# Hidden-state combinations reloaded from DRAM in two halves, with the ScalarE rounding pass paced per half

A Trainium2 kernel in raw Bass, reviewed for correctness before it was run.

## The reference

~~~python
import jax, jax.numpy as jnp
from jax import lax
import numpy as np
D_MODEL = 1024
BATCH = 1
SEQ = 1024
DEPTH = 1
MIX_WIDTH = D_MODEL
ATTN_WIDTH = MIX_WIDTH // 2
RET_WIDTH = MIX_WIDTH - ATTN_WIDTH
HEAD_DIM = 64
N_Q_HEADS = ATTN_WIDTH // HEAD_DIM
N_KV_HEADS = 2
GQA_GROUP = N_Q_HEADS // N_KV_HEADS
WINDOW = 128
BLOCK = 128
RET_HEADS = 4
RET_DK = RET_WIDTH // RET_HEADS
RET_DV = RET_WIDTH // RET_HEADS
CHUNK = 128
D_FF = 4 * D_MODEL
EPS = 1e-6
NEG_INF = -1e30
IN_SPLITS = (ATTN_WIDTH, N_KV_HEADS * HEAD_DIM, N_KV_HEADS * HEAD_DIM, RET_HEADS * RET_DK, RET_HEADS * RET_DK, RET_HEADS * RET_DV, RET_WIDTH)
IN_WIDTH = ATTN_WIDTH + 2 * N_KV_HEADS * HEAD_DIM + 2 * RET_HEADS * RET_DK + RET_HEADS * RET_DV + RET_WIDTH
kernel_name = 'hybrid_swa_sink_retention_adaln_block'
def rms_norm(x, gain):
    xf = x.astype(jnp.float32)
    y = xf * lax.rsqrt(jnp.mean(xf * xf, axis=-1, keepdims=True) + EPS)
    return (y * gain.astype(jnp.float32)).astype(x.dtype)
def alibi_slopes(n):
    return jnp.exp2(-8.0 * jnp.arange(1, n + 1, dtype=jnp.float32) / n)
def with_previous_block(t):
    prev = jnp.concatenate([jnp.zeros_like(t[:, :1]), t[:, :-1]], axis=1)
    return jnp.concatenate([prev, t], axis=2)
def sliding_window_sink_attention(q, k, v, q_gain, k_gain, sinks):
    b, s = q.shape[0], q.shape[1]
    nb = s // BLOCK
    q = rms_norm(q, q_gain).reshape(b, nb, BLOCK, N_KV_HEADS, GQA_GROUP, HEAD_DIM)
    k = with_previous_block(rms_norm(k, k_gain).reshape(b, nb, BLOCK, N_KV_HEADS, HEAD_DIM))
    v = with_previous_block(v.reshape(b, nb, BLOCK, N_KV_HEADS, HEAD_DIM))
    scores = jnp.einsum('bnqkgd,bnskd->bnkgqs', q, k, preferred_element_type=jnp.float32) * (HEAD_DIM ** -0.5)
    q_pos = jnp.arange(BLOCK)[:, None]
    k_pos = jnp.arange(2 * BLOCK)[None, :]
    dist = q_pos + BLOCK - k_pos
    valid = (dist >= 0) & (dist < WINDOW)
    valid = valid[None] & ((jnp.arange(nb)[:, None, None] > 0) | (k_pos[None] >= BLOCK))
    bias = -alibi_slopes(N_Q_HEADS)[:, None, None] * dist.astype(jnp.float32)
    scores = scores + bias.reshape(N_KV_HEADS, GQA_GROUP, BLOCK, 2 * BLOCK)
    scores = jnp.where(valid[None, :, None, None], scores, NEG_INF)
    sink = jnp.broadcast_to(sinks.astype(jnp.float32).reshape(N_KV_HEADS, GQA_GROUP, 1, 1), scores.shape[:-1] + (1,))
    probs = jax.nn.softmax(jnp.concatenate([scores, sink], axis=-1), axis=-1)[..., :-1]
    out = jnp.einsum('bnkgqs,bnskd->bnqkgd', probs.astype(v.dtype), v)
    return out.reshape(b, s, ATTN_WIDTH)
def multiscale_retention(q, k, v, g, norm_gain):
    b, s = q.shape[0], q.shape[1]
    nc = s // CHUNK
    f32 = jnp.float32
    qc = q.astype(f32).reshape(b, nc, CHUNK, RET_HEADS, RET_DK)
    kc = k.astype(f32).reshape(b, nc, CHUNK, RET_HEADS, RET_DK) * (RET_DK ** -0.5)
    vc = v.astype(f32).reshape(b, nc, CHUNK, RET_HEADS, RET_DV)
    log_gamma = jnp.log1p(-jnp.exp2(-5.0 - jnp.arange(RET_HEADS, dtype=f32)))
    idx = jnp.arange(CHUNK, dtype=f32)
    rel = idx[:, None] - idx[None, :]
    decay_in = jnp.where(rel >= 0, jnp.exp(log_gamma[:, None, None] * jnp.maximum(rel, 0.0)), 0.0)
    q_decay = jnp.exp(log_gamma[None, :] * (idx[:, None] + 1.0))
    k_decay = jnp.exp(log_gamma[None, :] * (CHUNK - 1.0 - idx[:, None]))
    chunk_decay = jnp.exp(log_gamma * CHUNK)
    inner = jnp.einsum('bnihd,bnjhd->bnhij', qc, kc) * decay_in
    o_inner = jnp.einsum('bnhij,bnjhe->bnihe', inner, vc)
    kv = jnp.einsum('bnjhd,bnjhe->bnhde', kc * k_decay[:, :, None], vc)
    def step(state, kv_n):
        return chunk_decay[None, :, None, None] * state + kv_n, state
    _, prev = lax.scan(step, jnp.zeros((b, RET_HEADS, RET_DK, RET_DV), f32), jnp.moveaxis(kv, 1, 0))
    prev = jnp.moveaxis(prev, 0, 1)
    o_cross = jnp.einsum('bnihd,bnhde->bnihe', qc, prev) * q_decay[:, :, None]
    o = (o_inner + o_cross).reshape(b, s, RET_HEADS, RET_DV)
    mu = jnp.mean(o, axis=-1, keepdims=True)
    var = jnp.mean(jnp.square(o - mu), axis=-1, keepdims=True)
    o = ((o - mu) * lax.rsqrt(var + EPS)).reshape(b, s, RET_WIDTH) * norm_gain.astype(f32)
    return (jax.nn.silu(g.astype(f32)) * o).astype(q.dtype)
def hybrid_layer(x, c_act, norm1_g, norm2_g, w_ada, b_ada, w_in, q_norm_g, k_norm_g, sinks, ret_norm_g, w_out, w_mlp1, w_mlp2):
    b, s = x.shape[0], x.shape[1]
    ada = (c_act @ w_ada + b_ada)[:, None, :]
    shift1, scale1, gate1, shift2, scale2, gate2 = jnp.split(ada, 6, axis=-1)
    h = rms_norm(x, norm1_g) * (1.0 + scale1) + shift1
    proj = h @ w_in
    offsets = np.cumsum(IN_SPLITS)[:-1].tolist()
    aq, ak, av, rq, rk, rv, rg = jnp.split(proj, offsets, axis=-1)
    attn = sliding_window_sink_attention(
        aq.reshape(b, s, N_Q_HEADS, HEAD_DIM),
        ak.reshape(b, s, N_KV_HEADS, HEAD_DIM),
        av.reshape(b, s, N_KV_HEADS, HEAD_DIM),
        q_norm_g, k_norm_g, sinks)
    ret = multiscale_retention(
        rq.reshape(b, s, RET_HEADS, RET_DK),
        rk.reshape(b, s, RET_HEADS, RET_DK),
        rv.reshape(b, s, RET_HEADS, RET_DV),
        rg, ret_norm_g)
    mixed = jnp.concatenate([attn.astype(x.dtype), ret.astype(x.dtype)], axis=-1) @ w_out
    x = x + gate1 * mixed
    h = rms_norm(x, norm2_g) * (1.0 + scale2) + shift2
    x = x + gate2 * (jnp.square(jax.nn.relu(h @ w_mlp1)) @ w_mlp2)
    return x
def setup_inputs(seed: int = 0) -> dict:
    key = jax.random.key(seed)
    ks = jax.random.split(key, 14)
    f32 = jnp.float32
    def normal(k, shape, scale):
        return jax.random.normal(k, shape, f32) * scale
    return {
        'x': normal(ks[0], (BATCH, SEQ, D_MODEL), 1.0),
        'c': normal(ks[1], (BATCH, D_MODEL), 1.0),
        'norm1_g': 1.0 + normal(ks[2], (DEPTH, D_MODEL), 0.05),
        'norm2_g': 1.0 + normal(ks[3], (DEPTH, D_MODEL), 0.05),
        'w_ada': normal(ks[4], (DEPTH, D_MODEL, 6 * D_MODEL), 0.5 * D_MODEL ** -0.5),
        'b_ada': normal(ks[5], (DEPTH, 6 * D_MODEL), 0.02),
        'w_in': normal(ks[6], (DEPTH, D_MODEL, IN_WIDTH), D_MODEL ** -0.5),
        'q_norm_g': 1.0 + normal(ks[7], (DEPTH, HEAD_DIM), 0.05),
        'k_norm_g': 1.0 + normal(ks[8], (DEPTH, HEAD_DIM), 0.05),
        'sinks': normal(ks[9], (DEPTH, N_Q_HEADS), 0.5),
        'ret_norm_g': 1.0 + normal(ks[10], (DEPTH, RET_WIDTH), 0.05),
        'w_out': normal(ks[11], (DEPTH, MIX_WIDTH, D_MODEL), MIX_WIDTH ** -0.5),
        'w_mlp1': normal(ks[12], (DEPTH, D_MODEL, D_FF), D_MODEL ** -0.5),
        'w_mlp2': normal(ks[13], (DEPTH, D_FF, D_MODEL), D_FF ** -0.5),
    }
def reference(x, c, norm1_g, norm2_g, w_ada, b_ada, w_in, q_norm_g, k_norm_g, sinks, ret_norm_g, w_out, w_mlp1, w_mlp2):
    c_act = jax.nn.silu(c)
    for layer in range(DEPTH):
        x = hybrid_layer(x, c_act, norm1_g[layer], norm2_g[layer], w_ada[layer], b_ada[layer], w_in[layer],
                         q_norm_g[layer], k_norm_g[layer], sinks[layer], ret_norm_g[layer], w_out[layer],
                         w_mlp1[layer], w_mlp2[layer])
    return x
_drawn_inputs = setup_inputs
def setup_inputs(seed=0):
    import zlib
    import numpy as np
    out = dict(_drawn_inputs(seed))
    spreads = {}
    factors = {'norm1_g': 3.787,
     'q_norm_g': 8.0,
     'k_norm_g': 8.0,
     'sinks': 200.0,
     'ret_norm_g': 7.364,
     'norm2_g': 8.0}
    for name, (base, spread) in spreads.items():
        noise = np.random.default_rng([zlib.crc32(name.encode()), seed]).standard_normal(out[name].shape)
        drawn = base * np.exp(spread * noise) if base else spread * noise
        out[name] = __import__('jax').numpy.asarray(drawn.astype(out[name].dtype))
    for name, factor in factors.items():
        out[name] = (out[name] * factor).astype(out[name].dtype)
    return out
~~~

## The kernel before

This version passed the check below.

Parts that the change does not touch are left out, as marked.

~~~python
from contextlib import ExitStack
import concourse.bass as bass
from concourse import mybir
F32 = mybir.dt.float32
F32R = mybir.dt.float32r
ALU = mybir.AluOpType
ACT = mybir.ActivationFunctionType
AX_X = mybir.AxisListType.X
P = 128
D = 1024
S = 1024
KT = D // P
NB = S // P
HALF = 512
HEAD = 64
NQ, NKV = 8, 2
GQA = NQ // NKV
RH = 4
FF = 4 * D
EPS = 1e-6
IN_W = 2816
TK, TV, TQ, RQ, RK, RG, RV = 0, 1, 2, 6, 10, 14, 18
N_PROJ = IN_W // P
N_OUT = D // P
XS = 4
HK = KT // 2
PAIRS = 16
CHUNK_PAIRS = 4
CHUNKS = PAIRS // CHUNK_PAIRS
T_A = N_PROJ
T_B = T_A + N_OUT
T_M = T_B + N_OUT
SLOPES = [2.0 ** (-8.0 * (h + 1) / NQ) for h in range(NQ)]
MASKED = 1e33
B11, B21, T2, T1, T3, B22, NT4 = range(7)
A11, A12, S2, S1, S3, S4, A22 = range(7)
AHEAD = 3
def up_order(p):
    return (S3, S1, S2, S4, A22) if p == 1 else (S1, S3, S2, S4, A22)
SEQUENCE = [(_p, _i) for _p in range(AHEAD) for _i in (A11, A12)]
# ... lines 41 to 45 left out
PRODUCT = {_wi: _n + 1 for _n, _wi in enumerate(SEQUENCE)}
SPLITS = [(0, A11), (0, A12), (0, S1), (0, S2), (0, S4), (0, S3), (0, A22)]
# ... lines 48 to 54 left out
SPLIT = {_wi: _n + 1 for _n, _wi in enumerate(SPLITS)}
UP_COPIES = [("e1", 0), ("e1", 1), ("e5", 0), ("e2", 0), ("e5", 1), ("e2", 1), ("e1", 2)]
UP_SUMS = [("e25", 0), ("c22", 0), ("c11", 1), ("c11", 0), ("c12", 0), ("e25", 1), ("c22", 1), ("c21", 0), ("c12", 1),
           ("c21", 1), ("c11", 2)]
SQUARES = [("b22", 0), ("b11", 0), ("b12", 0), ("b21", 0), ("b22", 1), ("b11", 1), ("b12", 1)]
# ... lines 60 to 65 left out
def count(table, name, p):
    return table.index((name, p)) + 1
def sum_order(w):
    return (S1, S2, S4, S3) if w == 0 else (S3, S1, S2, S4) if w == 1 else (S1, S3, S2, S4)
FIRST_LOADS = (B11, B21, T1, T2, T3, B22, NT4)
STORED = (B11, B22, T1, T2, T3, B21, NT4)
C_ID, C_BLK, C_DIST, C_DEC, C_QDEC, C_KDEC = 0, 128, 256, 512, 1024, 1536
C_CHUNK = 1540
C_SLOPE = 1544
C_W = 1552
# ... lines 76 to 93 left out
def hybrid_layer(nc, x, c, norm1_g, norm2_g, w_ada, b_ada, w_in, q_norm_g, k_norm_g, sinks,
                 ret_norm_g, w_out, w_mlp1, w_mlp2, consts, x_spill, out):
    ctx = ExitStack()
    with ctx:
        KB = 1024
        BASE = 16512
        ACTS, REG, WTS, TMPB, TMP = BASE, BASE + 64 * KB, BASE + 160 * KB, BASE + 184 * KB, BASE + 200 * KB
# ... lines 101 to 106 left out
        CMB = {B11: (ACTS, ACTS + 8 * KB), B22: (ACTS + 16 * KB, ACTS + 24 * KB), B21: (ACTS + 32 * KB, ACTS + 40 * KB),
# ... lines 108 to 115 left out
        RAW = [[[WTS + (4 * o + 2 * l) * KB for l in range(2)] for o in range(2)],
# ... lines 117 to 141 left out
        ADA_ROWS = [ACTS + 16 * KB, ACTS + 24 * KB, ACTS + 48 * KB, ACTS + 56 * KB, REG + 16 * KB, REG + 24 * KB, REG + 32 * KB,
# ... lines 143 to 178 left out
        OST = [TMPB + 4 * m * KB for m in range(4)] + [WTS, WTS + 4 * KB, ACTS, ACTS + 4 * KB]
        ost = [at(f"ost{m}", [NB, P], OST[m]) for m in range(KT)]
        ps = ctx.enter_context(nc.psum_tensor("ps", [P, 8, HALF], F32))
# ... lines 182 to 185 left out
        HALVES = [slice(0, HALF), slice(HALF, S)]
# ... lines 187 to 192 left out
        def sem(name):
            return ctx.enter_context(nc.semaphore(name))
# ... lines 195 to 239 left out
        s_stb11, s_stb22, s_stt, s_stb21 = (sem("b11_stored"), sem("b22_stored"), sem("hidden_sums_stored"), sem("b21_stored"))
        s_cl = [sem(f"combination_loaded_{i}") for i in range(7)]
        s_ch, s_clo, s_evd = sem("combination_hi"), sem("combination_split"), sem("down_product_added")
        s_ftr, s_ost = sem("final_transposed"), sem("out_staged")
# ... lines 244 to 259 left out
        h_spill = nc.dram_tensor("h_spill", (CHUNKS, 7, P, CHUNK_PAIRS, HALF), F32, kind="Internal").ap()
# ... lines 261 to 279 left out
        def up_bank(p, name):
            banks = ((0, 1, 7, 6), (4, 5, 1, 5))[p] if p < 2 else ((2, 3, 6, 1), (0, 7, 4, 5))[p % 2]
            return ps[:, banks["XWVY".index(name)], :]
        def down_bank(w, name):
            return ps[:, ((2, 3, 6), (1, 7, 0))[w % 2]["XWZ".index(name)], :]
        TURN_BANK, LAST_BANK = 4, 2
        def n_e1(p):
# ... lines 287 to 299 left out
        def n_c21(p):
            return count(UP_SUMS, "c21", p)
        def n_b11(p):
            return count(SQUARES, "b11", p)
        def n_b22(p):
            return count(SQUARES, "b22", p)
        def n_b12(p):
            return count(SQUARES, "b12", p)
        def n_b21(p):
            return count(SQUARES, "b21", p)
        ST_B22, ST_T1, ST_T2, ST_T3, ST_B21, ST_NT4 = 2, 3, 4, 5, 6, 7
        def loads_of(q):
            return FIRST_LOADS if q == 0 else tuple(range(7))
        def piece(q, i, part):
            return 14 * q + 2 * loads_of(q).index(i) + part + 1
        def halves_of(part):
            return slice(2 * part, 2 * part + 2)
        DOWN = (("X", True, 0, 0), ("W", True, 0, 0), ("X", False, 0, 1), ("Z", True, 1, 1), ("X", False, 1, 1),
                ("Z", False, 0, 1), ("X", False, 1, 0))
        ACC1 = 0
        NU = NB * NKV
        T_ATT = TQ + GQA
        ADA_OPS = 2
        ADA_TURN = {KT * (j + 1) // ADA_OPS + 1: j for j in range(4)}
        assert max(ADA_TURN) < RV and NU == N_PROJ - T_ATT
        OUT_A = [(0, 0), (1, 0), (0, 1), (1, 1)] + [(m, half) for m in range(2, N_OUT) for half in range(2)]
        NORM2_UNITS = {N_OUT + 1: 1, N_OUT + 2: 1, N_OUT + 3: 1, N_OUT + 4: 1, N_OUT + 5: 1, N_OUT + 6: 1, N_OUT + 7: 2}
        assert sum(NORM2_UNITS.values()) == KT
        EARLY_HI = {4: [(0, A11), (0, A12)], 5: [(0, S1)], 6: [(0, S2)], 7: [(0, S4)], 8: [(0, S3), (0, A22)],
                    10: [(1, A11)], 12: [(1, A12)]}
        EARLY_LO = {b + 1: splits for b, splits in EARLY_HI.items()}
        def n_sqa(u):
            return u + 1 - (u + 1) // KT
        @block.sync
        def _(sp):
            sp.dma_start(vrow[V_C:V_C + KT, :], c.rearrange("b (t p) -> (b t) p", p=P)).then_inc(s_c, 16)
            sp.dma_start(cst[:, 0:C_BLK], consts[:, 0:C_BLK]).then_inc(s_id, 16)
            for n in range(NB):
                if n >= XS:
                    sp.wait_ge(s_xtp, n - XS + 1)
                    sp.wait_ge(s_ssq, n - XS + 1)
                sp.dma_start(xin[:, n % XS, :], x[0, n * P:(n + 1) * P, :]).then_inc(s_xin[n], 16)
            w_in_k = w_in[0].rearrange("(k p) n -> p k n", p=P)
            w_in_q = w_in[0][:, 0:NQ * HEAD].rearrange("(k p) (g n) -> p k g n", p=P, g=NKV)
            w_out_q = w_out[0][0:NQ * HEAD, :].rearrange("(g k d) n -> g d k n", g=NKV, k=GQA)
            w_out_r = w_out[0][NQ * HEAD:, :].rearrange("(k p) n -> p k n", p=P)
            w1_k = w_mlp1[0].rearrange("(k p) n -> p k n", p=P)
            w2_k = w_mlp2[0].rearrange("(k p) n -> p k n", p=P)
            def load(slot, src, ks=KT):
                sp.dma_start(w_raw[:, slot, 0:ks, :], src).then_inc(s_raw[slot], 16)
            w_ada_k = w_ada[0].rearrange("(b p) n -> p b n", p=P)
            def load_rows(k):
                for j in range(2):
                    sp.dma_start(ada_rows[k][:, :, j, :], w_ada_k[:, :, j * D + k * P:j * D + (k + 1) * P]).then_inc(s_rows[k], 16)
            def load_pair(w):
                if w < PAIRS:
                    q, j = divmod(w, CHUNK_PAIRS)
                    rows, cols = 0, ((KT * q + j) * P, (KT * q + HK + j) * P)
                else:
                    q, j = divmod(w - PAIRS, CHUNK_PAIRS)
                    rows, cols = KT * q, (2 * j * P, (2 * j + 1) * P)
                w_k = w1_k if w < PAIRS else w2_k
                for o in range(2):
                    for l in range(2):
                        sp.dma_start(raw_of(w)[o][l][:, :, :],
                                     w_k[:, rows + HK * l:rows + HK * (l + 1), cols[o]:cols[o] + P]).then_inc(s_rawm[w % 2], 16)
            load_rows(0)
            for t in range(T_M):
                wait(sp, s_wlo, t - 1)
                if TQ <= t < TQ + GQA:
                    for g in range(NKV):
                        col = (t - TQ) * HEAD
                        sp.dma_start(w_raw[:, t % 2, :, g * HEAD:(g + 1) * HEAD],
                                     w_in_q[:, :, g, col:col + HEAD]).then_inc(s_raw[t % 2], 16)
                elif t < N_PROJ:
                    col = NQ * HEAD + t * P if t < TQ else (t + RH) * P if RG <= t < RV else (
                        t - RH) * P if t >= RV else t * P
                    load(t % 2, w_in_k[:, :, col:col + P])
                elif t < T_B:
                    for g in range(NKV):
                        sp.dma_start(w_raw[g * HEAD:(g + 1) * HEAD, t % 2, 0:HK, :],
                                     w_out_q[g][:, :, tokens(t - T_A)]).then_inc(s_raw[t % 2], 16)
                else:
                    load(t % 2, w_out_r[:, :, tokens(t - T_B)], HK)
                if t == 1:
                    for k in range(1, KT - 1):
                        load_rows(k)
                    sp.wait_ge(s_xtp, NB)
                    sp.wait_ge(s_ssq, NB)
                    load_rows(KT - 1)
                    sp.dma_start(cst[:, C_BLK:], consts[:, C_BLK:]).then_inc(s_cst, 16)
                if t == T_B + 2:
                    sp.wait_ge(s_mma, 2 * N_OUT)
                    sp.wait_ge(s_rt, NB)
                    sp.wait_ge(s_inn, NB)
                    sp.wait_ge(s_qd, NB - 1)
                    load_pair(0)
            sp.wait_ge(s_wlo, T_M)
            load_pair(1)
            def store(p, sem_done, dst, src):
                q, j = divmod(p, CHUNK_PAIRS)
                sp.dma_start(h_spill[q, dst, :, j, :].rearrange("i p n -> p i n"), stage[:, src, :]).then_inc(sem_done, 16)
            def store_b11(p):
                sp.wait_ge(s_sq, n_b11(p))
                store(p, s_stb11, slice(0, 1), slice(p % 2, p % 2 + 1))
            def store_b22(p):
                sp.wait_ge(s_sq, n_b22(p))
                store(p, s_stb22, slice(1, 2), slice(ST_B22, ST_B22 + 1))
            def store_sums(p):
                sp.wait_ge(s_tt, 4 * p + 3)
                store(p, s_stt, slice(2, 5), slice(ST_T1, ST_T3 + 1))
            def store_b21(p):
                sp.wait_ge(s_tt, 4 * p + 4)
                store(p, s_stb21, slice(5, 7), slice(ST_B21, ST_NT4 + 1))
            def load_combination(q, i, dst):
                sp.dma_start(dst[:, :, :], h_spill[q, STORED.index(i)]).then_inc(s_cl[i], 16)
            def load_in_place(q, i):
                sp.wait_ge(s_pd, PRODUCT[PAIRS - 1 + CHUNK_PAIRS * q, i])
                load_combination(q, i, cmb_f[i])
            def hidden_stored(q):
                for s in (s_stb11, s_stb22, s_stt, s_stb21):
                    sp.wait_ge(s, 16 * CHUNK_PAIRS * (q + 1))
            for p in range(PAIRS):
                sp.wait_ge(s_wlm, SPLIT[p, A22])
                if p == 1:
                    sp.wait_ge(s_s, 4 * p + 4)
                load_pair(p + 2)
                if p:
                    store_sums(p - 1)
                    store_b21(p - 1)
                if p == 0:
                    store_b22(0)
                    store_b11(0)
                    continue
                if p == 1:
                    store_b22(1)
                    store_b11(1)
                    continue
                if p == 2:
                    store_b11(2)
                if p + 1 < PAIRS:
                    store_b11(p + 1)
                    if p == PAIRS - 2:
                        hidden_stored(0)
                        load_in_place(0, B11)
                        load_in_place(0, B21)
                    store_b22(p)
            for i in FIRST_LOADS[2:]:
                load_in_place(0, i)
            for w in range(PAIRS, 2 * PAIRS):
                q, pp = divmod(w - PAIRS, CHUNK_PAIRS)
                if w + 2 < 2 * PAIRS:
                    sp.wait_ge(s_wlm, SPLIT[w, A22])
                    load_pair(w + 2)
                if w == PAIRS + 1:
                    store_b22(PAIRS - 1)
                    store_sums(PAIRS - 1)
                    store_b21(PAIRS - 1)
                if pp == 1 and q + 1 < CHUNKS:
                    hidden_stored(q + 1 if q else CHUNKS - 1)
                    if q:
                        sp.wait_ge(s_clo, piece(q, B21, 1))
                    load_combination(q + 1, B11, early[0])
                    load_combination(q + 1, B21, early[1])
                if pp == CHUNK_PAIRS - 1 and q + 1 < CHUNKS:
                    for i in (T2, T1, T3, B22, NT4):
                        load_in_place(q + 1, i)
            for i in range(4):
                sp.wait_ge(s_ost, KT - 1 + i)
                m, half = ((6, 0), (7, 1), (6, 1), (7, 0))[i]
                blocks = slice(half * NB // 2, (half + 1) * NB // 2)
                sp.dma_start(out_t[:, blocks, tokens(m)], ost[m][:, blocks, :]).then_inc(s_last, 16)
            sp.wait_ge(s_last, 64)
        @block.gpsimd
        def _(pool):
            pool.dma_start(vrow[V_BADA:V_BADA + 48, :], b_ada.rearrange("l (t p) -> (l t) p", p=P)).then_inc(s_vrow, 16)
            pool.dma_start(vrow[V_N1:V_N1 + KT, :], norm1_g.rearrange("l (t p) -> (l t) p", p=P)).then_inc(s_vrow, 16)
            pool.dma_start(vrow[V_N2:V_N2 + KT, :], norm2_g.rearrange("l (t p) -> (l t) p", p=P)).then_inc(s_vrow, 16)
            pool.dma_start(vrow[V_RET:V_RET + RH, :], ret_norm_g.rearrange("l (t p) -> (l t) p", p=P)).then_inc(s_vrow, 16)
            for row, g in ((V_QG, q_norm_g), (V_KG, k_norm_g)):
                for half in range(2):
                    pool.dma_start(vrow[row:row + 1, half * HEAD:(half + 1) * HEAD], g).then_inc(s_vrow, 16)
            pool.dma_start(sink[:, :], sinks[0].partition_broadcast(P)).then_inc(s_sink, 16)
            pool.wait_ge(s_vec, 1)
            pool.tensor_scalar(qg8[:, :], vec[:, V_QG:V_QG + 1], HEAD ** -0.5, vec[:, V_KG:V_KG + 1], ALU.mult,
                               ALU.mult).then_inc(s_vec, 1)
            pool.wait_ge(s_sink, 16)
            pool.tensor_scalar(nsink[:, :], sink[:, :], -1.0, None, ALU.mult).then_inc(s_vec, 1)
            def load_ada2(u):
                j, k = divmod(u, KT)
                if u >= 2:
                    pool.wait_ge(s_acc, ACC1 + u - 1)
                pool.dma_start(wada2[:, u % 2, :],
                               w_ada[0, k * P:(k + 1) * P, (2 + j) * D:(3 + j) * D]).then_inc(s_wada2[u % 2], 16)
            pool.wait_ge(s_adap, KT)
            pool.wait_ge(s_ssq, NB)
            pool.wait_ge(s_xt, NB)
            for u in range(4 * KT):
                load_ada2(u)
                if 2 <= u < KT + 2:
                    pool.dma_start(x_spill[u - 2], xt[:, u - 2, :]).then_inc(s_spill, 16)
            def back(m):
                pool.dma_start(x1t[:, m, :], x_spill[m]).then_inc(s_back[m], 16)
            pool.wait_ge(s_spill, 16 * KT)
            pool.wait_ge(s_acc, ACC1 + 4 * KT)
            back(0)
            back(1)
            pool.wait_ge(s_sc, NB)
            back(2)
            pool.wait_ge(s_pv, NB)
            back(3)
            def q_decayed(n):
                wait(pool, s_o, n)
                pool.tensor_tensor(qd[:, :, :], proj[:, RQ:RQ + RH, tokens(n)],
                                   cst[:, C_QDEC:C_QDEC + RH * P].rearrange("p (h n) -> p h n", h=RH),
                                   ALU.mult).then_inc(s_qd, 1)
            pool.wait_ge(s_evp, RQ + RH)
            for m in range(4, KT):
                pool.wait_ge(s_amix, HK + m - 3)
                back(m)
            pool.wait_ge(s_pt, NB)
            for n in range(1, NB):
                q_decayed(n)
            def weight_sum(w, i):
                (a11, a12), (a21, _) = raw_of(w)
                out, (s1, s2) = wm_f[:, blocks_of(i), :], (wm_f[:, blocks_of(s), :] for s in (S1, S2))
                slot_free(pool, w, i)
                if i == sum_order(w)[0]:
                    raw_loaded(pool, w)
                if i == S1:
                    pool.tensor_tensor(out, a21[:, :, :], raw_of(w)[1][1][:, :, :], ALU.add).then_inc(s_s, 1)
                elif i == S2:
                    pool.wait_ge(s_s, 4 * w + sum_order(w).index(S1) + 1)
                    pool.tensor_tensor(out, s1, a11[:, :, :], ALU.subtract).then_inc(s_s, 1)
                elif i == S4:
                    pool.wait_ge(s_s, 4 * w + sum_order(w).index(S2) + 1)
                    pool.tensor_tensor(out, a12[:, :, :], s2, ALU.subtract).then_inc(s_s, 1)
                else:
# ... lines 538 to 945 left out
        def _(act):
# ... lines 947 to 1075 left out
                wait(act, s_o, n)
                wait(act, s_kv, n)
                act.activation(flat(rvn[:, :, :]), ps[:, 3, :], ACT.Copy).then_inc(s_rvn, 1)
            def ret_hi(n):
                act.wait_ge(s_rvl, n + 1)
                act.activation(act_hi[:, HK:, tokens(n)], rvl[:, :, :], ACT.Copy).then_inc(s_rhi, 1)
            def ret_norm(n):
                act.wait_ge(s_var, n + 1)
                act.activation(rsd[:, :], mv[:, :, 1], ACT.Sqrt, bias=eps[:, :]).then_inc(s_rsd, 1)
                act.wait_ge(s_nmr, n + 1)
                wait(act, s_ot, n)
                for h in range(RH):
                    on = act.activation(onr[:, h, :], ps[:, 5, tokens(h)], ACT.Identity,
                                        bias=nmr[:, h:h + 1], scale=rri[:, h:h + 1])
                on.then_inc(s_on, 1)
            probs_copy(NB - 1)
            split_next(T_A)
            attn_store(NB - 1)
            attn_hi(1)
            ret_v(0)
            for n in range(1, NB + 1):
                if 1 < n < N_OUT - 1 or n == NB:
                    split_next(T_A + n)
                if n >= 2:
                    ret_hi(n - 2)
                if n < NB:
                    ret_v(n)
                if n == N_OUT - 1:
                    act.wait_ge(s_in, NB)
                    act.wait_ge(s_qd, NB - 1)
                    split_next(T_A + n)
                ret_norm(n - 1)
                if n == 1:
                    split_next(T_A + n)
            def norm2_sd(half):
                act.wait_ge(s_ss2, half + 1)
                act.activation(sd2[:, half, :], ps[:, 7, 0:HK], ACT.Sqrt, bias=eps[:, :], scale=1.0 / D).then_inc(s_sd2, 1)
            def weight_hi(w, i):
                out = hi_of(w, i)
                if i in (A11, A12, A22):
                    raw_loaded(act, w)
                    slot_free(act, w, i)
                    o, l = ((0, 0), (0, 1), (1, 1))[(A11, A12, A22).index(i)]
                    act.activation(out, raw_of(w)[o][l][:, :, :], ACT.Copy).then_inc(s_whm, 1)
                else:
                    act.wait_ge(s_s, 4 * w + sum_order(w).index(i) + 1)
                    act.activation(out, wm_f[:, blocks_of(i), :], ACT.Copy).then_inc(s_whm, 1)
            unit = [0]
            def shifted(dst):
                half, k = divmod(unit[0], KT)
                return act.activation(dst, ht2[:, unit[0] % 2, :], ACT.Identity, bias=ada[:, 3 * KT + k:3 * KT + k + 1])
            def norm2_first():
                k = unit[0]
                act.wait_ge(s_h2, unit[0] + 1)
                shifted(cmb_f[T2 if k < HK else NT4][:, k % HK, :])
                shifted(cmb_hi[B11 if k < HK else B21][:, k % HK, :]).then_inc(s_f2, 1)
                unit[0] += 1
            def norm2_second():
                k = unit[0] - KT
                act.wait_ge(s_h2, unit[0] + 1)
                if k < HK:
                    shifted(cmb_f[T3][:, k, :]).then_inc(s_f2, 1)
                else:
                    shifted(cmb_f[B22][:, k - HK, :])
                    shifted(cmb_hi[B22][:, k - HK, :]).then_inc(s_f2, 1)
                unit[0] += 1
            def sums_hi(n, i, part):
                act.wait_ge(s_tf, n)
                if i in (T2, NT4):
                    act.wait_ge(s_pd, PRODUCT[1 if i == T2 else 2, A12])
                h = halves_of(part)
                act.activation(cmb_hi[i][:, h, :], cmb_f[i][:, h, :], ACT.Copy).then_inc(s_th, 1)
            for b in range(2 * N_OUT):
                half, m = divmod(b, N_OUT)
                if b < N_OUT - 2:
                    split_next(T_B + b + 1)
                if b == 2:
                    ret_hi(NB - 1)
                if b == N_OUT:
                    norm2_sd(0)
                act.wait_ge(s_evb, b + 1)
                if b == N_OUT + 1:
                    act.wait_ge(s_ss2, 1)
                elif b >= 2:
                    act.wait_ge(s_sqa, n_sqa(b - 2))
                act.activation(sq2[:, b % 2, :], x1t[:, m, HALVES[half]], ACT.Square).then_inc(s_sq2, 1)
                for w, i in EARLY_HI.get(b, ()):
                    weight_hi(w, i)
                for n in range(NORM2_UNITS.get(b, 0)):
                    if (b, n) == (2 * N_OUT - 1, 1):
                        norm2_sd(1)
                    norm2_first()
            weight_hi(2, A11)
            weight_hi(2, A12)
            def e1(p):
                act.wait_ge(s_pd, PRODUCT[p, A11])
                if p == 0:
                    act.wait_ge(s_ss2, 2)
                if p >= 2:
                    act.wait_ge(s_tt, 4 * (p - 2) + 1)
                    act.wait_ge(s_stb11, 16 * p)
                act.activation(stage[:, p % 2, :], up_bank(p, "X"), ACT.Copy).then_inc(s_ec, 1)
            def e5(p):
                act.wait_ge(s_pd, PRODUCT[p, S1])
                if p:
                    act.wait_ge(s_tt, 4 * (p - 1) + 3)
                    act.wait_ge(s_stb22, 16 * p)
                act.activation(stage[:, ST_B22, :], up_bank(p, "V"), ACT.Copy).then_inc(s_ec, 1)
            def e2(p):
                act.wait_ge(s_cd, n_e25(p))
                if p:
                    act.wait_ge(s_tt, 4 * (p - 1) + 4)
                    act.wait_ge(s_stb21, 16 * p)
                act.activation(stage[:, ST_B21, :], up_bank(p, "X"), ACT.Copy).then_inc(s_ec, 1)
            def combination_hi(q, i):
                act.wait_ge(s_cl[i], 16 * (q + 1))
                src = early[(B11, B21).index(i)] if q and i in (B11, B21) else cmb_f[i]
                act.wait_ge(s_pd, PRODUCT[PAIRS - 1 + CHUNK_PAIRS * q, i])
                for part in range(2):
                    act.activation(cmb_hi[i][:, halves_of(part), :], src[:, halves_of(part), :], ACT.Copy).then_inc(s_ch, 1)
            for _ in range(3):
                norm2_second()
            sums_hi(1, T1, 0)
            norm2_second()
            e1(0)
            norm2_second()
            sums_hi(2, T1, 1)
            norm2_second()
            sums_hi(3, T3, 0)
            norm2_second()
            norm2_second()
            sums_hi(5, T3, 1)
            e1(1)
            sums_hi(4, T2, 0)
            sums_hi(6, T2, 1)
            e5(0)
            sums_hi(7, NT4, 0)
            sums_hi(8, NT4, 1)
            e2(0)
            for p in range(PAIRS):
                if p >= 2:
                    weight_hi(p, A22)
                    if p == 2:
                        e1(2)
                    if p + 1 < PAIRS:
                        e1(p + 1)
                if p:
                    e5(p)
                if p and p + 1 < PAIRS:
                    weight_hi(p + 2, A11)
                    weight_hi(p + 2, A12)
                weight_hi(p + 1, S3)
                weight_hi(p + 1, S1)
                if p == 0:
                    weight_hi(1, A22)
                else:
                    e2(p)
                if p == PAIRS - 1:
                    combination_hi(0, T1)
                weight_hi(p + 1, S2)
                if p == PAIRS - 1:
                    combination_hi(0, T2)
                weight_hi(p + 1, S4)
                if p == PAIRS - 2:
                    combination_hi(0, B11)
                    combination_hi(0, B21)
            def stage_out(m):
                act.wait_ge(s_ftr, 2 * m + 2)
                if m == 4:
                    act.wait_ge(s_wlm, SPLIT[2 * PAIRS - 1, A22])
                act.activation(ost[m][:, :, :].rearrange("p (h b) n -> p h (b n)", h=2),
                               ps[:, TURN_BANK:TURN_BANK + 2, :], ACT.Copy).then_inc(s_ost, 1)
            for w in range(PAIRS, 2 * PAIRS):
                q, pp = divmod(w - PAIRS, CHUNK_PAIRS)
                more, ends = w + 1 < 2 * PAIRS, pp == CHUNK_PAIRS - 1 and q + 1 < CHUNKS
                weight_hi(w, A22)
                if pp == 0:
                    combination_hi(q, T3)
                if more:
                    weight_hi(w + 1, A11)
                if pp == 0:
                    combination_hi(q, B22)
                if ends:
                    combination_hi(q + 1, B11)
                if more:
                    weight_hi(w + 1, A12)
                if pp == 0:
                    combination_hi(q, NT4)
                if ends:
                    combination_hi(q + 1, B21)
                if q == CHUNKS - 1 and pp:
                    stage_out(2 * pp - 2)
                if more:
                    weight_hi(w + 1, S3)
                if ends:
                    combination_hi(q + 1, T2)
                if more:
                    weight_hi(w + 1, S1)
                if q == CHUNKS - 1 and pp:
                    stage_out(2 * pp - 1)
                if more:
                    weight_hi(w + 1, S2)
                if ends:
                    combination_hi(q + 1, T1)
                if more:
                    weight_hi(w + 1, S4)
            for i, (m, half, bank) in enumerate(((6, 0, TURN_BANK), (7, 1, TURN_BANK + 1), (6, 1, LAST_BANK),
                                                  (7, 0, LAST_BANK + 1))):
                act.wait_ge(s_ftr, 2 * (KT - 2) + i + 1)
                act.activation(flat(ost[m][:, half * NB // 2:(half + 1) * NB // 2, :]), ps[:, bank, :],
                               ACT.Copy).then_inc(s_ost, 1)
        @block.vector
        def _(dve):
            own = [0]
            def link(ins):
                own[0] += 1
                ins.then_inc(s_dve, 1)
                dve.wait_ge(s_dve, own[0])
            def split_lo(t, slot):
                ks = k_tiles(t)
                dve.wait_ge(s_whi, t + 1)
                if t >= T_B:
                    m = t - T_B
                    dve.tensor_tensor(wo_lo[:, m, :, :], w_raw[:, slot, 0:ks, :], wo_hi[:, m, :, :].bitcast(F32),
                                      ALU.subtract).then_inc(s_wlo, 1)
                    return
                if t == 2:
                    dve.tensor_tensor(we_lo[:, 0, :, :], w_raw[:, 0, :, :], we_hi[:, 0, :, :].bitcast(F32),
                                      ALU.subtract).then_inc(s_wlo, 1)
                    return
                dve.tensor_tensor(w_lo[:, slot, 0:ks, :], w_raw[:, slot, 0:ks, :], w_hi[:, slot, 0:ks, :].bitcast(F32),
                                  ALU.subtract).then_inc(s_wlo, 1)
            def split_next(t):
                split_lo(t + 1, (t + 1) % 2)
            link(dve.memset(eps[:, :], EPS))
# ... lines 1311 to 1335 left out
            def ada_vector(j, bank, turned):
                dst = ada[:, j * KT:(j + 1) * KT]
                dve.wait_ge(s_adat, turned)
                dve.tensor_reduce(dst, ps[:, bank:bank + 2, :].rearrange("p b (m r) -> p (b m) r", r=P), AX_X,
                                  ALU.add).then_inc(s_adar, 1)
                dve.wait_ge(s_adar, turned)
                bias = vec[:, V_BADA + j * KT:V_BADA + (j + 1) * KT]
                if j in (1, 4):
                    gain, a = (V_N1, a1) if j == 1 else (V_N2, a2)
                    link(dve.scalar_tensor_tensor(out=dst, in0=dst, scalar=1.0, in1=bias, op0=ALU.add, op1=ALU.add))
                    link(dve.tensor_tensor(a[:, :], dst, vec[:, gain:gain + KT], ALU.mult))
                else:
                    link(dve.tensor_tensor(dst, dst, bias, ALU.add))
            dve.wait_ge(s_vec, 3)
            def modulation(k):
# ... lines 1351 to 1553 left out
            def weight_lo(w, i):
                dve.wait_ge(s_whm, SPLIT[w, i])
                if i in (A11, A12, A22):
                    o, l = ((0, 0), (0, 1), (1, 1))[(A11, A12, A22).index(i)]
                    src = raw_of(w)[o][l][:, :, :]
                else:
                    dve.wait_ge(s_s, 4 * w + sum_order(w).index({S1: S2, S2: S4}.get(i, i)) + 1)
                    src = wm_f[:, blocks_of(i), :]
                dve.tensor_tensor(lo_of(w, i), src, hi_of(w, i).bitcast(F32), ALU.subtract).then_inc(s_wlm, 1)
# ... lines 1563 to 1578 left out
            def norm2_lo(n):
                dve.wait_ge(s_f2, 2 * n + 2)
                i, h = (B11 if n < 2 else B21), halves_of(n % 2)
                dve.tensor_tensor(cmb_lo[i][:, h, :], cmb_f[T2 if n < 2 else NT4][:, h, :], cmb_hi[i][:, h, :].bitcast(F32),
                                  ALU.subtract).then_inc(s_act2, 1)
# ... lines 1584 to 1587 left out
            for b in range(2 * N_OUT):
# ... lines 1589 to 1602 left out
                for _ in range(NORM2_UNITS.get(b, 0)):
                    norm2_unit()
            def sums_f(i, part):
                h = halves_of(part)
                t1, t2, t3, b22, nt4 = (cmb_f[c][:, h, :] for c in (T1, T2, T3, B22, NT4))
                if i == T1:
                    dve.wait_ge(s_f2, KT + 2 * part + 2)
                    dve.tensor_tensor(t1, t3, t2, ALU.subtract).then_inc(s_tf, 1)
                elif i == T3:
                    dve.wait_ge(s_f2, KT + HK + 2 * part + 2)
                    dve.tensor_tensor(t3, b22, t3, ALU.subtract).then_inc(s_tf, 1)
                elif i == T2:
                    dve.wait_ge(s_tf, 2 * part + 3)
                    dve.tensor_tensor(t2, t3, t2, ALU.add).then_inc(s_tf, 1)
                else:
                    dve.wait_ge(s_tf, 2 * part + 4)
                    dve.tensor_tensor(nt4, nt4, t2, ALU.subtract).then_inc(s_tf, 1)
            def sums_lo(n, i, part):
                wait(dve, s_th, n)
                h = halves_of(part)
                dve.tensor_tensor(cmb_lo[i][:, h, :], cmb_f[i][:, h, :], cmb_hi[i][:, h, :].bitcast(F32),
                                  ALU.subtract).then_inc(s_tl, 1)
# ... lines 1625 to 1654 left out
            def last_sum(p):
# ... lines 1656 to 1658 left out
                dve.tensor_tensor(stage[:, ST_NT4, :], stage[:, ST_B21, :], stage[:, ST_T2, :], ALU.subtract).then_inc(s_tt, 1)
            def combination_lo(q, i, part):
                dve.wait_ge(s_ch, piece(q, i, part))
                src = early[(B11, B21).index(i)] if q and i in (B11, B21) else cmb_f[i]
                h = halves_of(part)
                dve.tensor_tensor(cmb_lo[i][:, h, :], src[:, h, :], cmb_hi[i][:, h, :].bitcast(F32),
                                  ALU.subtract).then_inc(s_clo, 1)
# ... lines 1666 to 1853 left out
_INS = ["x", "c", "norm1_g", "norm2_g", "w_ada", "b_ada", "w_in", "q_norm_g", "k_norm_g", "sinks", "ret_norm_g",
        "w_out", "w_mlp1", "w_mlp2"]
def kernel(**inputs):
# ... lines 1857 to 1861 left out
    for name in _INS:
        a = np.ascontiguousarray(inputs[name])
        arrays[f"in_{name}_dram"] = a
        args.append(nc.dram_tensor(f"in_{name}_dram", a.shape, mybir.dt.from_np(a.dtype), kind="ExternalInput").ap())
    arrays["shape_constants"] = shape_constants()
    args.append(nc.dram_tensor("shape_constants", (P, C_W), F32, kind="ExternalInput").ap())
    args.append(nc.dram_tensor("x_spill", (KT, P, S), F32, kind="Internal").ap())
    args.append(nc.dram_tensor("out_0_dram", (1, S, D), F32, kind="ExternalOutput").ap())
# ... lines 1870 to 1873 left out
~~~

## The change

Each hidden-state combination comes back from `h_spill` as one 1 MiB DMA, and ScalarE cannot start rounding it into `cmb_hi` until all of it has arrived. The change issues the load as two half transfers along the block axis. ScalarE waits for the first half, rounds it, then waits for the second. The first activation can then overlap the second half's transfer, which shortens the path to the first down-projection products of each chunk.

~~~diff
--- before.py
+++ after.py
@@ -411,9 +411,11 @@
             def store_b21(p):
                 sp.wait_ge(s_tt, 4 * p + 4)
                 store(p, s_stb21, slice(5, 7), slice(ST_B21, ST_NT4 + 1))
             def load_combination(q, i, dst):
-                sp.dma_start(dst[:, :, :], h_spill[q, STORED.index(i)]).then_inc(s_cl[i], 16)
+                for part in range(2):
+                    h = halves_of(part)
+                    sp.dma_start(dst[:, h, :], h_spill[q, STORED.index(i), :, h, :]).then_inc(s_cl[i], 16)
             def load_in_place(q, i):
                 sp.wait_ge(s_pd, PRODUCT[PAIRS - 1 + CHUNK_PAIRS * q, i])
                 load_combination(q, i, cmb_f[i])
             def hidden_stored(q):
@@ -1187,12 +1189,12 @@
                     act.wait_ge(s_tt, 4 * (p - 1) + 4)
                     act.wait_ge(s_stb21, 16 * p)
                 act.activation(stage[:, ST_B21, :], up_bank(p, "X"), ACT.Copy).then_inc(s_ec, 1)
             def combination_hi(q, i):
-                act.wait_ge(s_cl[i], 16 * (q + 1))
                 src = early[(B11, B21).index(i)] if q and i in (B11, B21) else cmb_f[i]
                 act.wait_ge(s_pd, PRODUCT[PAIRS - 1 + CHUNK_PAIRS * q, i])
                 for part in range(2):
+                    act.wait_ge(s_cl[i], 16 * (2 * q + part + 1))
                     act.activation(cmb_hi[i][:, halves_of(part), :], src[:, halves_of(part), :], ACT.Copy).then_inc(s_ch, 1)
             for _ in range(3):
                 norm2_second()
             sums_hi(1, T1, 0)
~~~

## The check

The check is the build for the chip, then a run in the instruction-level simulator with its race detector on. The run must end, and the outputs must be finite and agree with the reference within bounds. The ways it can end:

A. it passes
B. a data race: two accesses to the same memory (SBUF, PSUM or DRAM) that nothing orders, a PSUM bank conflict among them
C. a semaphore race: a wait that different increments can meet, or an increment or clear that is not ordered with a wait and can change what the wait sees
D. deadlock or hang: instructions wait on each other for ever, whether the build finds the cycle, the simulator stops, or the run times out
E. NaN or inf turns up in an output or on the way
F. wrong values: finite, but they differ from the reference by more than the check allows
G. a read of memory that was never written or still holds another tile's data, or an access out of bounds
H. the build refuses the kernel: no space, an operand or instruction that the hardware rules do not allow, or a check of the builder such as low-precision accumulation
I. the chip stops the program with an error

## The review, before the run

**Semaphore `s_cl[i]` (highest risk).** `load_combination` now issues two DMAs back to back from SP, with no wait between them. Both end in `.then_inc(s_cl[i], 16)`. Chunk q therefore takes the count from 32q to 32q+32.

The consumer waits `act.wait_ge(s_cl[i], 16 * (2 * q + part + 1))`. For q = 0 the values are 16 and then 32; for q = 3 they are 112 and 128. The totals match over all four chunks, so no wait is starved.

The part 1 wait needs every increment issued so far, so it is sound. The part 0 wait asks for 16 while 32 are in flight. Nothing says that those 16 come from the first DMA.

The Trainium skill's "DMA: Bandwidth & Descriptors" says that a DMA's 16 is a sum of separate engine completions. It adds that two in-flight DMAs on one semaphore can satisfy the lower threshold before the first has landed, and that the same issuing queue gives no completion order.

Each half is 128 partitions by 4 KiB, so all 16 engines take part. Eight engines finishing both halves give 16 while the other eight have not delivered part 0. That leaves 64 partitions of `src[:, 0:2, :]` old when the activation reads them. If a DMA's increment is instead taken as one step of 16, the second DMA alone can still meet the wait.

**Whether something else orders it.** The other wait in `combination_hi` is `act.wait_ge(s_pd, PRODUCT[...])`. SP waits on that same count before an in-place load, so it orders the buffer's release and not the data's arrival. No later SP instruction separates the two halves. The first exposure is `load_in_place(0, B11)` at `p == PAIRS - 2`, read by `combination_hi(0, B11)`.

**How the rest of the kernel treats shared DMA semaphores.**
- `s_xin[n]`, `s_back[m]` and `s_rows[k]` are one per transfer or group.
- `s_id` and `s_cst` are separate for two parts of one tensor.
- `s_last` is waited only at its total of 64.
- `s_stb11` takes many stores, but `e1(p)` waits `16 * p` before store p can exist, so its partial counts are ordered.

The visible code has no precedent for a wait on part of a set of concurrent DMAs.

**Across chunks.** In-place loads for q+1 wait for the last product of chunk q that used `i`, which follows the rounding of both halves. Early loads for q ≥ 1 wait `s_clo` at `piece(q, B21, 1)`. The early load during q = 0 follows `s_wlm` at `SPLIT[PAIRS + 1, A22]`. ScalarE reaches that split after both `combination_hi(0, B11)` and `combination_hi(0, B21)`. Increments of different chunks do not mix.

**Deadlock.** The `s_pd` wait now comes before the `s_cl` wait. Both were already required on the same engine and no instruction between them signals anyone, so the reorder adds no cycle.

**Shapes and bounds.** `halves_of` gives 0:2 and 2:4. The source `h_spill[q, STORED.index(i), :, h, :]` is [128, 2, 512], and the destination half matches. The two halves cover the tile exactly. dtype stays F32 on both sides.

**Store before load.** `hidden_stored(q)` still waits for the complete stores of the chunk before any half is read.

**Downstream.** `s_ch` still gets two increments per combination, so `piece(q, i, part)` holds. VectorE reads the same half after ScalarE, so it inherits the weak ordering of part 0. PSUM is not touched.

**Numerics.** If the data arrives in time, values are bit-identical. A stale read would be finite old data, but the race detector should object before outputs are compared.

The least trustworthy place is the part 0 wait on `s_cl[i]`. The main alternatives are a detector that treats one queue's DMAs as completing in order, or one that reports the unordered read of `src` instead of the ambiguous wait.

Chances: A 11%, B 9%, C 75%, D 1%, E 0.5%, F 2%, G 0.5%, H 0.5%, I 0.5%.

Forecast: C

## The result

The version failed with a semaphore race.

~~~text
SemaphoreRace: Activation (I-8080) waits for semaphore $236 combination_loaded_0 >= 16, which can be met by SP (I-508) (incremented it to 16) and also by SP (I-509) (incremented it to 32): on hardware the wait may pass after either.
~~~

## The repair

A later version passed the same check. Against the failing version:

~~~diff
--- before.py
+++ after.py
@@ -232,19 +232,19 @@
         s_ones = sem("ones_set")
         s_diag2, s_rinv2 = sem("x1_diag_ready"), sem("x1_rms_inverse_spread")
         s_h2, s_f2, s_act2 = sem("normed2"), sem("normed2_shifted"), sem("normed2_split")
         s_tf, s_th, s_tl = sem("normed2_sums"), sem("normed2_sums_hi"), sem("normed2_sums_split")
         s_rawm = [sem("mlp_raw_loaded_0"), sem("mlp_raw_loaded_1")]
         s_s, s_whm, s_wlm = sem("weight_sums"), sem("mlp_weights_hi"), sem("mlp_weights_split")
         s_pd, s_ec, s_cd = sem("product_done"), sem("product_copied"), sem("up_sum_done")
         s_sq, s_tt = sem("squares_written"), sem("hidden_sums_written")
         s_stb11, s_stb22, s_stt, s_stb21 = (sem("b11_stored"), sem("b22_stored"), sem("hidden_sums_stored"), sem("b21_stored"))
-        s_cl = [sem(f"combination_loaded_{i}") for i in range(7)]
+        s_cl = [[sem(f"combination_loaded_{i}_{part}") for part in range(2)] for i in range(7)]
         s_ch, s_clo, s_evd = sem("combination_hi"), sem("combination_split"), sem("down_product_added")
         s_ftr, s_ost = sem("final_transposed"), sem("out_staged")
         out_t = out[0].rearrange("(b p) n -> p b n", p=P)
         block = ctx.enter_context(nc.Block())
         def wait(eng, s, v):
             if not isinstance(v, int) or v > 0:
                 eng.wait_ge(s, v)
         def wait_used(eng, t):
             if t >= T_A:
@@ -408,19 +408,19 @@
             def store_sums(p):
                 sp.wait_ge(s_tt, 4 * p + 3)
                 store(p, s_stt, slice(2, 5), slice(ST_T1, ST_T3 + 1))
             def store_b21(p):
                 sp.wait_ge(s_tt, 4 * p + 4)
                 store(p, s_stb21, slice(5, 7), slice(ST_B21, ST_NT4 + 1))
             def load_combination(q, i, dst):
                 for part in range(2):
                     h = halves_of(part)
-                    sp.dma_start(dst[:, h, :], h_spill[q, STORED.index(i), :, h, :]).then_inc(s_cl[i], 16)
+                    sp.dma_start(dst[:, h, :], h_spill[q, STORED.index(i), :, h, :]).then_inc(s_cl[i][part], 16)
             def load_in_place(q, i):
                 sp.wait_ge(s_pd, PRODUCT[PAIRS - 1 + CHUNK_PAIRS * q, i])
                 load_combination(q, i, cmb_f[i])
             def hidden_stored(q):
                 for s in (s_stb11, s_stb22, s_stt, s_stb21):
                     sp.wait_ge(s, 16 * CHUNK_PAIRS * (q + 1))
             for p in range(PAIRS):
                 sp.wait_ge(s_wlm, SPLIT[p, A22])
                 if p == 1:
@@ -1187,19 +1187,19 @@
                 act.wait_ge(s_cd, n_e25(p))
                 if p:
                     act.wait_ge(s_tt, 4 * (p - 1) + 4)
                     act.wait_ge(s_stb21, 16 * p)
                 act.activation(stage[:, ST_B21, :], up_bank(p, "X"), ACT.Copy).then_inc(s_ec, 1)
             def combination_hi(q, i):
                 src = early[(B11, B21).index(i)] if q and i in (B11, B21) else cmb_f[i]
                 act.wait_ge(s_pd, PRODUCT[PAIRS - 1 + CHUNK_PAIRS * q, i])
                 for part in range(2):
-                    act.wait_ge(s_cl[i], 16 * (2 * q + part + 1))
+                    act.wait_ge(s_cl[i][part], 16 * (q + 1))
                     act.activation(cmb_hi[i][:, halves_of(part), :], src[:, halves_of(part), :], ACT.Copy).then_inc(s_ch, 1)
             for _ in range(3):
                 norm2_second()
             sums_hi(1, T1, 0)
             norm2_second()
             e1(0)
             norm2_second()
             sums_hi(2, T1, 1)
             norm2_second()
~~~

## Why

**The fault.** The changed `load_combination` starts two DMAs from SP with no wait between them. Both carry `.then_inc(s_cl[i], 16)`. The changed `combination_hi` waits on that one semaphore at two levels, through `act.wait_ge(s_cl[i], 16 * (2 * q + part + 1))`. For part 0 this asks for half of what is already in flight.

**The message, counted out.** `combination_loaded_0` is `s_cl[0]`, and index 0 is `B11`. A threshold of 16 comes only from q = 0 and part = 0, since 16 * (0 + 0 + 1) = 16. The increments to 16 and to 32 are the first two on this semaphore. They are the two halves issued by `load_in_place(0, B11)` under `if p == PAIRS - 2:`. So ScalarE's wait before it rounds the first half of `B11` can be met by either half's transfer, because nothing fixes which one arrives first. The checker reports that ambiguity.

The part 1 wait is sound: 32 * (q + 1) needs every increment issued up to that chunk. By the same arithmetic, the part 0 waits of the other six combinations in chunk 0, and those on the in-place loads of later chunks (48, 80 and 112), are just as ambiguous. The message shown names only the first; no report on the others is shown.

The version before had no such level. It had one DMA per combination and chunk and waited for 16 * (q + 1), which is every increment issued so far.

**What removes it.** Three lines of the repair act together:
- `s_cl = [[sem(f"combination_loaded_{i}_{part}") for part in range(2)] for i in range(7)]` gives each half its own semaphore.
- `.then_inc(s_cl[i][part], 16)` lets only that half's DMA raise it.
- `act.wait_ge(s_cl[i][part], 16 * (q + 1))` asks for that half's full count, 16 to 64 over the four chunks.

Each semaphore now has at most one transfer in flight. The load for chunk q + 1 is held until ScalarE has consumed chunk q. In-place loads wait on `s_pd` for the last product of the old chunk. Early loads for q ≥ 1 wait on `s_clo` at `piece(q, B21, 1)`. The early load during q = 0 follows `sp.wait_ge(s_wlm, SPLIT[w, A22])` for w = `PAIRS + 1`, and ScalarE feeds that split only after `combination_hi(0, B11)` and `combination_hi(0, B21)`.

This is a cure and not a silencing. A count of 16 * (q + 1) on the half's own semaphore means that this half of chunk q has landed, which is the fact the activation needs. The Trainium skill's "DMA: Bandwidth & Descriptors" asks for one semaphore per transfer in flight for this reason.

**What is not at fault by itself.** The split into halves, the slices with `halves_of`, and the move of the `s_pd` wait ahead of the `s_cl` wait all stay in the version that passed.

**Not settled.** No run shows whether stale data would have been read, what values it would have held, or whether the checker would also have reported the read of `src` as a data race. No run shows what time the split saves. Going back to a wait for 32 * (q + 1) before both halves should also remove the ambiguity, at the price of the overlap (not run).

## On a chip

It could do harm on a chip. The Trainium skill's "DMA: Bandwidth & Descriptors" says that each engine adds its own +1 and that a lower threshold on a shared semaphore can pass on a mix of two DMAs' completions, with stale partitions seen on trn2 in one test program. Here ScalarE could round old bytes of the first half into `cmb_hi` with no error raised; no chip run of this kernel is shown.

## The review in hindsight

The review named the fault and chose the right letter. The deciding step was "The part 0 wait asks for 16 while 32 are in flight." It came from setting the thresholds 16 and 32 beside the two `.then_inc(s_cl[i], 16)` of one call. The review then looked for some other ordering and found that `s_pd` covers only the release of the buffer. It also placed the first exposure at `load_in_place(0, B11)`, which agrees with `combination_loaded_0 >= 16` in the message.

One claim goes further than the code shown: "A stale read would be finite old data". For chunk 0, what `cmb_f[B11]` holds before its first load is not visible, so neither finiteness nor initialisation was established. This did not affect the forecast.

The sentence about the second DMA alone meeting the wait fits the message, which names either DMA as able to meet it. For a chip, the stronger case is the mixture of engine completions that the review worked out just before it.

## What to carry to other kernels

When one DMA is split into several so that a consumer can start early, look again at the semaphore: a wait below the total of all transfers in flight on it does not say which of them has landed. Either wait for the full total, or give each part its own semaphore and wait for that part's full count. In both cases check that the next trip's transfer on that semaphore cannot be issued before either the wait has passed or the transfers that it counts are known to have landed. Totals that match over every trip show that enough increments exist for each wait, but they do not show that an intermediate wait has a single meaning.
